# A change to a kernel

A Trainium2 kernel in Tile. Each change is traced through the code before it is run; then its result is given, and at the end why.

## The inputs

From the reference program:

~~~python
D_MODEL = 1024
BATCH = 1
SEQ = 512
DEPTH = 2
N_EVEN = (DEPTH + 1) // 2
N_ODD = DEPTH // 2
GRID_W = 64
CONV_DIM = 512
CONV_WIDTH = 31
SSM_DIM = 512
SSM_GROUP = 16
SSM_GROUPS = SSM_DIM // SSM_GROUP
SSM_STATE = 64
MIX_DIM = CONV_DIM + SSM_DIM
AB_IN_DIM = 2 * CONV_DIM + SSM_DIM
NA_HEADS = 16
NA_HEAD_DIM = D_MODEL // NA_HEADS
NA_WIN_ROWS = 8
NA_WIN_COLS = 16
FFN_DIM = -(-(8 * D_MODEL) // (3 * 256)) * 256
NORM_EPS = 1e-6
LN_EPS = 1e-5
MASK_VALUE = -1e30
kernel_name = 'hybrid_conv_s5_natten_encoder'
~~~

The reference program's inputs, by name, type and shape:

~~~text
x: float32 [1, 512, 1024]
mix_norm: float32 [2, 1024]
ffn_norm: float32 [2, 1024]
ffn_w_gate: float32 [2, 1024, 2816]
ffn_w_up: float32 [2, 1024, 2816]
ffn_w_down: float32 [2, 2816, 1024]
ab_w_in: float32 [1, 1024, 1536]
conv_w: float32 [1, 31, 512]
conv_b: float32 [1, 512]
conv_ln_g: float32 [1, 512]
conv_ln_b: float32 [1, 512]
ssm_lambda_re: float32 [1, 2, 32, 64]
ssm_lambda_im: float32 [1, 2, 32, 64]
ssm_log_step: float32 [1, 2, 32]
ssm_b_re: float32 [1, 2, 32, 64, 16]
ssm_b_im: float32 [1, 2, 32, 64, 16]
ssm_c_re: float32 [1, 2, 32, 16, 64]
ssm_c_im: float32 [1, 2, 32, 16, 64]
ssm_d: float32 [1, 512]
ssm_glu_w: float32 [1, 512, 512]
ssm_glu_b: float32 [1, 512]
ab_w_out: float32 [1, 1024, 1024]
na_w_qkv: float32 [1, 1024, 3072]
na_q_norm: float32 [1, 64]
na_k_norm: float32 [1, 64]
na_rpb: float32 [1, 16, 15, 31]
na_w_out: float32 [1, 1024, 1024]
~~~

## The kernel

This version passes the check below. Parts that the changes do not touch are left out, as marked.

~~~python
from collections import deque
from contextlib import ExitStack
import concourse.bass as bass
import concourse.tile as tile
from concourse import mybir
from concourse._compat import with_exitstack
from concourse.masks import make_identity
F32 = mybir.dt.float32
F32R = mybir.dt.float32r
I32 = mybir.dt.int32
AF = mybir.ActivationFunctionType
ALU = mybir.AluOpType
AX = mybir.AxisListType
PSUM = bass.MemoryType.PSUM
DRAM = bass.MemoryType.DRAM
# ... lines 16 to 21 stand in the diff
LNA, MAH = (1, 3, 5), (0, 1, 2)
KW, VW = 64, 64
ZT, ZC = 500, -1000
MIDS = (2, 0, 3, 1)
P = 128
D = 1024
KD = 8
S = 512
NF = 22
G = 32
# ... lines 32 to 44 left out
class Weights:
    RAW, HL = 3, 3
    def __init__(self, nc, pool, aps, whole=0):
# ... lines 48 to 50 left out
        self.on_pool, self.charge = (), None
    def load(self):
# ... lines 53 to 56 left out
        a, b = ap.shape[1], ap.shape[2]
        t = self.pool.tile([P, a, b], F32, tag="wraw", name="wraw", bufs=self.RAW)
# ... lines 59 to 61 left out
    def split(self):
# ... lines 63 to 72 left out
        hi = self.pool.tile(list(raw.shape), F32R, tag="whi", name="whi", bufs=self.HL)
        lo = self.pool.tile(list(raw.shape), F32R, tag="wlo", name="wlo", bufs=self.HL)
        self.nc.scalar.activation(out=hi, in_=raw, func=AF.Copy)
        eng = self.nc.gpsimd if i in self.on_pool else self.nc.vector
        eng.tensor_tensor(out=lo, in0=raw, in1=hi.bitcast(F32), op=ALU.subtract)
        if eng is self.nc.vector and self.charge is not None:
            self.charge(1200)
# ... lines 80 to 82 left out
    def next(self):
        i = self.pos
        while self.n_hl <= i:
            self.split()
        self.pos += 1
        return self.hl.pop(i)
    def ahead(self):
        if self.hold:
            while self.n_raw < self.pos + self.RAW:
                self.load()
            return
        while self.n_hl < min(self.pos + self.HL - 1, len(self.aps)):
            self.split()
@with_exitstack
def tile_hybrid_encoder(ctx, tc, x, mix_norm, ffn_norm, ffn_w_gate, ffn_w_up, ffn_w_down,
# ... lines 98 to 102 left out
    V, A, PE, PL = nc.vector, nc.scalar, nc.tensor, nc.gpsimd
# ... lines 104 to 136 left out
    const = ctx.enter_context(tc.tile_pool(name="const", bufs=1))
    xp = ctx.enter_context(tc.tile_pool(name="xp", bufs=1))
    wp = ctx.enter_context(tc.tile_pool(name="wp", bufs=1))
    sm = ctx.enter_context(tc.tile_pool(name="sm", bufs=1))
    dr = ctx.enter_context(tc.tile_pool(name="dr", bufs=1, space=DRAM))
    ctx.enter_context(tc.manual_schedule())
    NIN = 12
    W = Weights(nc, wp, seq, NIN)
    psp = ctx.enter_context(tc.tile_pool(name="psp", bufs=1, space=PSUM))
    def psa(name="psa"):
        return psp.tile([P, 512], F32, tag="a", name=name, bufs=4)
    def psb(name="psb"):
        return psp.tile([P, 512], F32, tag="b", name=name, bufs=4)
# ... lines 150 to 161 left out
    def tmp(shape, tag, bufs=2, dt=F32):
        return sm.tile(shape, dt, tag=tag, name=tag, bufs=bufs)
# ... lines 164 to 174 left out
    def rsqrt(v, n, add, scale):
        a = tmp([P, n], "rs_a")
        i1 = tmp([P, n], "rs_i1", dt=I32)
        i2 = tmp([P, n], "rs_i2", dt=I32)
        y = tmp([P, n], "rs_y", bufs=3)
        t = tmp([P, n], "rs_t")
        V.tensor_scalar(out=a, in0=v, scalar1=scale, scalar2=add, op0=ALU.mult, op1=ALU.add)
        V.tensor_scalar(out=i1, in0=a.bitcast(I32), scalar1=1, scalar2=None,
                        op0=ALU.logical_shift_right)
        V.tensor_scalar(out=i2, in0=i1, scalar1=-1.0, scalar2=1597463007.0,
                        op0=ALU.mult, op1=ALU.add)
# ... lines 186 to 192 left out
    def bcast(r, half=False):
        ps = psb("bc")
        for j in range(4):
            dg = tmp([P, P], "diag")
            V.tensor_scalar(out=dg, in0=ident, scalar1=r[:, j:j + 1], scalar2=None, op0=ALU.mult)
            PE.matmul(out=ps[:, j * P:(j + 1) * P], lhsT=ones, rhs=dg, start=True, stop=True)
        b = tmp([P, S], "rstdB", bufs=1)
        A.activation(out=b, in_=ps, func=AF.Copy)
        return b
    def split_x(src, gain, hi, lo):
        A.activation(out=hi, in_=src, func=AF.Copy, scale=gain)
        V.scalar_tensor_tensor(out=lo, in0=src, scalar=gain, in1=hi.bitcast(F32),
                               op0=ALU.mult, op1=ALU.subtract)
    class Ssq:
        def __init__(self):
            self.acc = None
        def add(self, xt):
            sq = tmp([P, S], "sq")
            A.activation(out=sq, in_=xt, func=AF.Square)
            if self.acc is None:
                self.acc = sq
            else:
                acc = tmp([P, S], "sqacc")
                V.tensor_tensor(out=acc, in0=self.acc, in1=sq, op=ALU.add)
# ... lines 217 to 225 left out
    class Background:
# ... lines 227 to 229 left out
        def add(self, gen, lane=None):
            self.jobs.append((gen, lane))
            return gen
        def step(self):
# ... lines 234 to 237 left out
            try:
                self.credit -= next(self.jobs[self.turn][0])
            except StopIteration:
                self.jobs.pop(self.turn)
        def tick(self, ns):
            self.credit = min(self.credit, CAP) + ns * self.share
            while self.credit > 0 and (self.jobs or self.fill):
                if self.jobs:
                    self.step()
                else:
                    self.step_fill()
        def step_fill(self):
            try:
                self.credit -= next(self.fill[0])
            except StopIteration:
                self.fill.pop(0)
        def charge(self, ns):
            self.credit -= ns
        def finish(self, gen):
            while any(g is gen for g, _ in self.jobs):
                self.step()
            while any(g is gen for g in self.fill):
                self.step_fill()
    bgV = Background(1.0)
    W.charge = bgV.charge
    def tick(ns):
        bgV.tick(ns)
    def cost(n, rate=0.96):
        return 75.0 + n / rate
    mixp = ctx.enter_context(ExitStack())
    mp = mixp.enter_context(tc.tile_pool(name="mp", bufs=1))
    early = ExitStack()
# ... lines 270 to 278 stand in the diff
        for v in shape[1:]:
            n *= v
        half[0] ^= 1
        t = work[:, half[0], 0:n]
        if len(shape) == 3:
            return t.rearrange("p (a b) -> p a b", a=shape[1])
        return t.rearrange("p (a b c) -> p a b c", a=shape[1], b=shape[2])
    vecs = pt([NROW, P], "vecs", ep)
    work = pt([P, 2, 512], "work", ep)
    AC = pt([P, G, NCH + 4], "AC")
# ... lines 289 to 291 left out
    un = half_xgl[:, 0].rearrange("p (g j c) -> p g j c", g=G, j=4)
    ppb = half_xgl[:, 1].rearrange("p (s q g n) -> p s q g n", s=2, q=2, g=4)
    lam = pt([96, 2, 64], "lam", ep)
    lst = pt([96, 2], "lst", ep)
    cwn = ep.tile([TAPS, 4, P], F32, tag="vt", name="cwn", bufs=2)
    xn, xpair = [], []
    xr = x[0].rearrange("(k t) d -> t k d", t=LCH)
    def load_x(j):
        if j % 2 == 0:
            xpair.append(pt([P, 2, D], ("U", "an")[j // 2]))
# ... lines 302 to 305 left out
    def load_vec(eng, r0, src):
        v = src.rearrange("l (k p) -> (l k) p", p=P)
        eng.dma_start(out=vecs[r0:r0 + v.shape[0]], in_=v)
# ... lines 309 to 314 left out
    A.activation(out=un[:, 0, 0], in_=ones[:, 0:16], func=AF.Silu)
    for _ in range(3):
        W.load()
    phases = [pt([P, 3, 256], "phase0", ep), xp.tile([P, 3, 256], F32, tag="x8", name="phase1")]
    braw = [phases[0].rearrange("p q n -> p (q n)")[:, 0:512].rearrange("p (g c) -> p g c", c=16),
            pt([P, G, 16], "braw1", ep)]
    for r, src in ((0, ssm_b_re), (1, ssm_b_im)):
        for d in range(2):
            nc.sync.dma_start(out=braw[r][64 * d:64 * d + 64], in_=src[0, d].rearrange("g n c -> n g c"))
# ... lines 324 to 330 left out
    cnat = wp.tile([P, 2, 4, 2, 64], F32, tag="wlo", name="cnat", bufs=3)
# ... lines 332 to 334 left out
    dcol = pt([P, G], "dcol", ep)
    PL.memset(dcol, 0.0)
    PL.dma_start(out=dcol[112:128], in_=ssm_d[0].rearrange("(g c) -> c g", g=G))
    dmask = pt([P, 16], "dmask", ep)
    PL.affine_select(out=dmask, in_=ones[:, 0:16], pattern=[[-1, 16]], compare_op=ALU.is_equal,
                     fill=0.0, base=-112, channel_multiplier=1)
    wpad = pt([P, 4, WPAD], "wpad")
    wv = pt([P, G, NLAG], "wv")
    mask16 = pt([P, 16], "mask16")
    pair = wpad.rearrange("p t s -> p (t s)")[:, 0:P]
    PL.memset(wpad, 0.0)
    wd = dr.tile([512, WPAD], F32, name="wd")
    CB = [pt([P, 2, 4, 2, 16], f"CB{i}", ep) for i in range(2)]
# ... lines 348 to 361 stand in the diff
        return ep.tile([P, n], F32, tag=f"pg{n}_{pc[0]}", name="pg")
    def tt(o, a, b, op):
        V.tensor_tensor(out=o, in0=a, in1=b, op=op)
        return cost(o.free_size())
# ... lines 366 to 372 left out
        V.scalar_tensor_tensor(out=o, in0=a, scalar=s, in1=b, op0=op0, op1=op1)
        return cost(o.free_size())
    def g_exp(o, v, w):
        tp = pbt([P, 5, w])
# ... lines 377 to 379 left out
        yield ts(n, t, MAGIC, None, ALU.subtract, None)
# ... lines 381 to 388 left out
    def g_sincos(si, co, th, w):
        tp = pbt([P, 5, w])
        t, r, z, s, c = (tp[:, i] for i in range(5))
        yield ts(t, th, 0.15915494309189535, MAGIC, ALU.mult, ALU.add)
        yield ts(t, t, MAGIC, None, ALU.subtract, None)
# ... lines 394 to 397 left out
        yield tt(z, r, r, ALU.mult)
# ... lines 399 to 407 left out
        yield tt(s, s, s, ALU.mult)
        yield ts(co, s, -2.0, 1.0, ALU.mult, ALU.add)
    def g_cmul(o_r, o_i, ar, ai, br, bi, t1, t2):
        yield tt(t1, ar, br, ALU.mult)
        yield tt(t2, ai, bi, ALU.mult)
        yield tt(o_r, t1, t2, ALU.subtract)
        yield tt(t1, ar, bi, ALU.mult)
        yield tt(t2, ai, br, ALU.mult)
        yield tt(o_i, t1, t2, ALU.add)
    def g_lockstep(*gens):
        gens = list(gens)
        while gens:
            for g in list(gens):
                try:
                    yield next(g)
                except StopIteration:
                    gens.remove(g)
    def g_params():
        lr, li = par[:, 0], par[:, 1]
        dt = pg()
        th, si, co = (pg(3 * G).rearrange("p (a g) -> p a g", a=3) for _ in range(3))
        x1 = pg(2 * G).rearrange("p (a g) -> p a g", a=2)
        yield from g_exp(dt, par[:, 2], G)
        yield tt(x1[:, 0], lr, dt, ALU.mult)
        yield tt(th[:, 0], li, dt, ALU.mult)
# ... lines 433 to 435 left out
        yield from g_lockstep(g_exp(*(v.rearrange("p a g -> p (a g)") for v in (m8, x1)), 2 * G),
                              g_sincos(*(v.rearrange("p a g -> p (a g)") for v in (si, co, th)), 3 * G))
        V.memset(pw[:, 0, 0], 1.0)
        V.memset(pw[:, 1, 0], 0.0)
        ar, ai = pw[:, 0, 1], pw[:, 1, 1]
        yield tt(ar, m8[:, 0], co[:, 0], ALU.mult)
        yield tt(ai, m8[:, 0], si[:, 0], ALU.mult)
        V.memset(et[:, 0, 0], 1.0)
        V.memset(et[:, 1, 0], 0.0)
        V.tensor_copy(out=et[:, 0, 1], in_=co[:, 1:3])
        V.tensor_copy(out=et[:, 1, 1], in_=si[:, 1:3])
        t1, t2, den, cr, ci, pr = (pg() for _ in range(6))
        t3, t4 = pg(), pg()
        u1, u2 = (pg(4 * G).rearrange("p (e g) -> p e g", e=4) for _ in range(2))
        def g_coef():
            yield tt(den, lr, lr, ALU.mult)
            yield tt(t1, li, li, ALU.mult)
            yield ts(pr, ar, 1.0, None, ALU.subtract, None)
            yield tt(den, den, t1, ALU.add)
            yield tt(t1, pr, lr, ALU.mult)
            yield tt(t2, ai, li, ALU.mult)
            V.reciprocal(out=den, in_=den)
            yield 280
            yield tt(t3, ai, lr, ALU.mult)
            yield tt(t4, pr, li, ALU.mult)
            yield tt(t1, t1, t2, ALU.add)
            yield tt(t3, t3, t4, ALU.subtract)
            yield tt(cr, t1, den, ALU.mult)
            yield tt(ci, t3, den, ALU.mult)
        def g_pow():
            for base, n in ((1, 1), (2, 2), (4, 4)):
                sh = [P, n, G]
                br, bi = (pw[:, q, base].unsqueeze(1).to_broadcast(sh) for q in range(2))
                yield from g_cmul(pw[:, 0, base + 1:base + 1 + n], pw[:, 1, base + 1:base + 1 + n],
                                  pw[:, 0, 1:1 + n], pw[:, 1, 1:1 + n], br, bi, u1[:, 0:n], u2[:, 0:n])
# ... lines 471 to 487 stand in the diff
        for base, n in ((1, 1), (2, 2), (4, 3)):
            br, bi = (v[:, base].unsqueeze(1).to_broadcast([P, n, 2 * G]) for v in ev)
# ... lines 490 to 513 stand in the diff
    V.tensor_copy(out=par, in_=pp0[:, 0:96].rearrange("p (a g) -> p a g", a=3))
    ps = psb("vec0")
    PE.transpose(out=ps[:, 0:16], in_=vecs[0:16], identity=ident[0:16, 0:16])
    A.activation(out=col[:, 0:16], in_=ps[:, 0:16], func=AF.Copy)
# ... lines 518 to 524 stand in the diff
    for j in range(4):
        for k in range(KD):
            PE.transpose(out=pxs[k][:, j * P:(j + 1) * P], in_=xn[j][:, k * P:(k + 1) * P], identity=ident)
    for k in range(KD):
        t = xtile("xT")
        A.activation(out=xg[:, k], in_=pxs[k], func=AF.Copy, scale=col[:, R_MIX0 + k:R_MIX0 + k + 1])
        A.activation(out=t, in_=pxs[k], func=AF.Copy)
        xT.append(t)
    kd = dr.tile([8, 16, 1024], F32, name="kd")
    kf = half_xgl[:, 0, 0:1024].rearrange("p (d g c) -> p d g c", d=2, g=G)
    def piece_t(i):
        for q in range(2):
            ps = psb("P")
            for g in range(4):
                PE.transpose(out=ps[:, g * P:(g + 1) * P],
                             in_=PB[i][:, q, g].rearrange("p b c -> p (b c)"), identity=ident)
            A.activation(out=ppb[:, i % 2, q], in_=ps.rearrange("p (g n) -> p g n", g=4), func=AF.Copy)
    def make_cb(i):
# ... lines 543 to 549 stand in the diff
        pk = psb("K")
        for g in range(4):
            for q in range(2):
                w = pb[:, q, g].rearrange("p b c -> p (b c)")
                for c in range(0, P, KW):
                    PE.matmul(out=pk[c:c + KW, g * 32:g * 32 + 32], lhsT=w[:, c:c + KW],
                              rhs=cb[:, q, g].rearrange("p d c -> p (d c)"),
                              start=(q == 0), stop=(q == 1))
        A.activation(out=kf[:, :, g0:g0 + 4],
                     in_=pk[:, 0:128].rearrange("p (g d c) -> p d g c", g=4, d=2), func=AF.Copy)
    pu = [psa("u") for _ in range(4)]
    for i in range(4):
        w = W.next()
        W.ahead()
        if i == 0:
            ss = tmp([P, 4], "hrs", 1)
# ... lines 566 to 568 left out
        for kk in range(2):
            k = 2 * i + kk
            for j in range(4):
                c = slice(j * P, (j + 1) * P)
                PE.matmul(out=pu[j], lhsT=xg[:, k, c], rhs=w[:, kk], start=(k == 0), stop=(k == 7))
        if i == 1:
# ... lines 575 to 580 stand in the diff
            ps = psb("vec")
            PE.transpose(out=ps[:, 0:NROW], in_=vecs, identity=ident[0:NROW, 0:NROW])
            for t in range(4):
                PE.transpose(out=ps[:, 64 + t * TAPS:64 + (t + 1) * TAPS], in_=cwn[:, t],
                             identity=ident[0:TAPS, 0:TAPS])
            A.activation(out=col[:, 16:NROW], in_=ps[:, 16:NROW], func=AF.Copy)
            A.activation(out=wpad[:, :, 8:8 + TAPS],
                         in_=ps[:, 64:64 + 4 * TAPS].rearrange("p (t j) -> p t j", t=4), func=AF.Copy)
            nc.sync.dma_start(out=wd.rearrange("(t p) s -> p t s", t=4), in_=wpad)
            wdb = wd[:, :]
            for t in range(LCH):
                p0 = 64 * (t % 2) + 16 * (t // 2)
                nc.sync.dma_start(out=wv[p0:p0 + 16],
                                  in_=bass.AP(tensor=wdb.tensor, offset=wdb.offset + t,
                                              ap=[[WPAD, 16], [16 * WPAD, G], [1, NLAG]]))
            A.activation(out=hgb, in_=col[:, R_GB:R_GB + 4], func=AF.Copy, scale=0.5)
        if i == 2:
            for r in range(2):
                ps = psb("ct")
# ... lines 600 to 607 stand in the diff
            for v, q, r, sg in ((0, 0, 0, 1.0), (0, 1, 1, 1.0), (1, 0, 1, -1.0), (1, 1, 0, 1.0)):
                A.activation(out=low[v][:, :, :, q], in_=et[:, r, :, 0].rearrange("p e g -> p g e"), func=AF.Copy,
                             scale=sg)
    for j in range(4):
# ... lines 612 to 614 left out
        else:
            A.activation(out=un[:, :, j], in_=v, func=AF.Copy, scale=rs0[:, j:j + 1])
    an = pt([P, G, 4, 16], "an")
    def proj(gate):
        po_ = [psa("zg" if gate else "za") for _ in range(4)]
        for i in range(4):
            w = W.next()
            W.ahead()
            order = [(kk, j) for j in range(4) for kk in range(2)]
            if i == 3 and not gate:
                bgV.credit = ZC
            for kk, j in order if i == 3 else sorted(order):
                k = 2 * i + kk
                c = slice(j * P, (j + 1) * P)
                PE.matmul(out=po_[j], lhsT=xg[:, k, c], rhs=w[:, kk], start=(k == 0), stop=(k == 7))
                if k == 7:
                    v = po_[j].rearrange("p (g c) -> p g c", c=16)
                    z = an[:, :, j]
                    if gate:
                        A.activation(out=z, in_=v, func=AF.Tanh, scale=hrs[:, j:j + 1])
                        A.activation(out=z, in_=z, func=AF.Identity, scale=hrs[:, j:j + 1],
                                     bias=hrs[:, j:j + 1])
                    else:
                        V.tensor_tensor(out=z, in0=z, in1=v, op=ALU.mult)
                        bgV.charge(610)
                tick(ZT if i == 3 and not gate else 650)
                yield 1
    def g_proj():
        yield from proj(True)
        yield from proj(False)
    proj_all = g_proj()
    tca = pt([P, 2, 2, 2, 16, NLAG], "tca")
# ... lines 647 to 649 left out
    def g_tc(n):
# ... lines 651 to 653 left out
        for c in range(16):
            A.activation(out=t[:, :, :, c], in_=wvs[:, :, n:n + 2], func=AF.Copy, scale=mask16[:, c:c + 1])
            yield 1
    def make_tc(n):
        if n != TCV:
            for _ in g_tc(n):
                pass
            return
        t = slots[n // 2 % 3]
        for i in range(2):
            tcs[n + i] = t[:, :, i]
# ... lines 665 to 670 stand in the diff
    def heavy(n):
        for _ in range(n):
            if next(proj_all, 0) == 0:
                return
    U = pt([P, G, NCH], "U")
    def to_chunks(src, dst):
        tick(2000)
        for b in range(4):
            for t2 in range(2):
                h = slice(64 * t2, 64 * t2 + 64)
# ... lines 681 to 685 left out
                A.activation(out=dst[h, b * 8:b * 8 + 8], in_=ps[0:64].rearrange("p (g k) -> p g k", g=8),
                             func=AF.Copy)
    S2 = pt([P, 2, G, NCH], "S2")
    PL.memset(S2[0:64, :, :, 0:1], 0.0)
    PL.memset(S2[64:128, :, :, NCH - 1:NCH], 0.0)
    decays = tmp([P, 2, 4, NCH], "rstdB", 1)
    PL.memset(decays[:, :, :, 0:1], 0.0)
    vin, phase, states = {}, {}, {}
    def run(*gens):
        for g in gens:
            for _ in g:
                pass
    def g_turn(i):
        e = phases[i % 2]
        phase[i] = e
        sh = [P, 4, 8, 16]
        gs = slice(4 * i, 4 * i + 4)
        w = [pbt(sh) for _ in range(2)]
        for r in range(2):
            high = et[:, r, :, 1, gs].rearrange("p e g -> p g e").unsqueeze(3).to_broadcast(sh)
            lo = low[r][:, gs].rearrange("p g b q -> p g (b q)").unsqueeze(2).to_broadcast(sh)
            yield tt(w[r], high, lo, ALU.mult)
        yield tt(e[:, 1:3].rearrange("p q (n b) -> p n b q", b=8),
                 w[0].rearrange("p g a (b q) -> p (g a) b q", q=2),
                 w[1].rearrange("p g a (b q) -> p (g a) b q", q=2), ALU.add)
    def scan_tables(i):
        e = phase[i]
        A.activation(out=e[:, 0], in_=e[:, 2], func=AF.Copy, scale=-1.0)
        A.activation(out=decays[:, i % 2, :, 1:], in_=m8[:, 1, 4 * i:4 * i + 4].unsqueeze(2).to_broadcast([P, 4, NCH - 1]),
                     func=AF.Copy)
    def g_scan(i):
        gs = slice(4 * i, 4 * i + 4)
        e = phase.pop(i)
        v, dk = vin.pop(i), decays[:, i % 2]
        m = work.rearrange("p o (q n) -> p o q n", q=2)
        z = tmp([P, 2, 256], "sqacc")
        def rows_of(first, do, dq):
            s0 = e[:, first]
            return bass.AP(tensor=s0.tensor, offset=s0.offset, ap=[list(s0.ap[0]), [256 * do, 2], [256 * dq, 2], [1, 256]])
        yield tt(m, rows_of(1, -1, 1), v.unsqueeze(1).to_broadcast([P, 2, 2, 256]), ALU.mult)
        yield tt(v, m[:, :, 0], m[:, :, 1], ALU.add)
        for q in range(2):
            V.tensor_tensor_scan(out=z[:, q], data0=dk.rearrange("p g k -> p (g k)"), data1=v[:, q],
                                 initial=0.0, op0=ALU.mult, op1=ALU.add)
# ... lines 730 to 736 stand in the diff
        sv = v.rearrange("p q (g k) -> p q g k", k=NCH)[:, :, :, 0:NCH - 1]
        yield tt(sv, mv[:, :, 0], mv[:, :, 1], ALU.add)
        states[i] = sv
    def put_states(i):
        gs = slice(4 * i, 4 * i + 4)
        sv = states.pop(i)
        A.activation(out=S2[0:64, :, gs, 1:NCH], in_=sv[0:64], func=AF.Copy)
        A.activation(out=S2[64:128, :, gs, NCH - 2::-1], in_=sv[64:128], func=AF.Copy)
    def piece_v(i):
        g0 = 4 * i
        pp = ppb[:, i % 2]
        pv = psb("v")
        for q in range(2):
            for g in range(4):
                for c in range(0, P, VW):
                    PE.matmul(out=pv[c:c + VW, (q * 4 + g) * 64:(q * 4 + g + 1) * 64], lhsT=pp[:, q, g, c:c + VW],
                              rhs=U[:, g0 + g] if c == 0 else U[:, g0 + g, ::-1], start=True, stop=True)
        v = ep.tile([P, 2, 256], F32, tag="vt", name="vt", bufs=2)
        A.activation(out=v, in_=pv.rearrange("p (q n) -> p q n", q=2), func=AF.Copy)
        vin[i] = v
    piece_t(1)
    to_chunks(un, U)
    piece_k(0)
    piece_k(1)
# ... lines 761 to 774 stand in the diff
            piece_k(i + 2)
        if i + 4 < NPC:
            make_cb(i + 4)
        heavy(HV[1])
        if i + 1 < NPC:
# ... lines 780 to 787 stand in the diff
            make_pb(i + 4)
        if i == 1:
            V.tensor_tensor(out=gqk, in0=col[:, R_QK:R_QK + 1], in1=col[:, R_QK + 1:R_QK + 2], op=ALU.mult)
            V.tensor_reduce(out=mask16, in_=ident.rearrange("p (b c) -> p c b", c=16), axis=AX.X, op=ALU.add)
        if i > 1:
            for _ in range(6):
                next(tc_early, 0)
# ... lines 795 to 807 stand in the diff
        return bass.AP(tensor=base.tensor, offset=base.offset + slot0 // 2 * 16 * 1024 + slot0 % 2 * 512,
                       ap=[[1024, 16 * nj]] + ([[16 * 1024, pairs]] if pairs > 1 else []) + [[1, run]])
    kfr = kf.rearrange("p d g c -> p d (g c)")
    for t2 in range(2):
# ... lines 812 to 815 left out
    T = xp.tile([P, LCH, G, 16], F32, tag="xgl", name="T")
    T2 = T.rearrange("p (m o) g c -> p m o (g c)", o=2)
    nc.sync.dma_start(out=T[0:64].rearrange("p (m o) g c -> p m (o g c)", o=2), in_=kd_ap(0, 4, 4, 1024))
    for o in range(2):
        nc.sync.dma_start(out=T2[64:128, :, o], in_=kd_ap(1 + o, 4, 4))
    heavy(100)
# ... lines 822 to 839 stand in the diff
        nc.sync.dma_start(out=cbB[64 * h:64 * h + 64],
                          in_=bass.AP(tensor=src.tensor, offset=src.offset, ap=[[0, 64], [1, 256]]))
    job_q = {(i, hf): g_q(i, hf) for i, hf in ((0, 0), (2, 0), (0, 1), (2, 1), (1, 0), (3, 0), (1, 1), (3, 1))}
    bgV.fill += job_q.values()
    for _ in tc_early:
        pass
    slots.append(xp.tile([P, 2, 2, 16, NLAG], F32, tag="xgh", name="tcb"))
    tick(1000)
    make_tc(4)
    yc = pt([P, LCH, 16, 16], "an")
    lns = tmp([P, 4, LCH], "lns", 1)
    for b in range(4):
        ps = psa("conv")
        for gi in range(4):
            n = 4 * b + gi
            t = tcs.pop(n)
            for l in range(5):
                for h in range(2):
                    PE.matmul(out=ps[64 * h:64 * h + 64, gi * P:gi * P + P],
                              lhsT=AC[:, 16 * h + n, l:l + NCH],
                              rhs=t[:, h, :, 8 * l:8 * l + 8],
# ... lines 861 to 867 stand in the diff
        V.tensor_reduce(out=lns[:, b], in_=yc[:, :, gs].rearrange("p t g c -> p t (g c)"), axis=AX.X, op=ALU.add)
        bgV.charge(1200)
    yn = xp.tile([P, LCH, 16, 16], F32, tag="xgh", name="yn")
    def out_y(i, hq, between=None):
        for key in ((i, hq), (i + 2, hq)):
            if key in job_q:
                bgV.finish(job_q[key])
        ps = psb("y")
        for gi in range(4):
            if gi == 2 and between is not None:
                between()
            gs = [h * 16 + i * 8 + hq * 4 + gi for h in range(2)]
            o = [ps[64 * h:64 * h + 64, gi * P:(gi + 1) * P] for h in range(2)]
            for h, g in enumerate(gs):
                PE.matmul(out=o[h], lhsT=U[:, g], rhs=T[:, :, g], start=True, stop=False)
# ... lines 883 to 889 stand in the diff
    GC = 0.7978845608028654
    yg = pt([P, 4, S], "AC")
    def out_t(ct):
        ps = psb("yT")
        chan(yn, ct, ps)
        A.activation(out=yg[:, ct], in_=ps, func=AF.Copy)
    def g_gelu(ct):
        y = yg[:, ct]
        z = tmp([P, S], "sq")
        w = tmp([P, S], "sqacc")
        A.activation(out=z, in_=y, func=AF.Square)
        yield 1
        V.scalar_tensor_tensor(out=w, in0=z, scalar=1.0 / 0.044715, in1=y, op0=ALU.add, op1=ALU.mult)
        yield 1
        A.activation(out=w, in_=w, func=AF.Tanh, scale=0.044715 * GC)
        yield 1
        V.scalar_tensor_tensor(out=y, in0=w, scalar=1.0, in1=y, op0=ALU.add, op1=ALU.mult)
        yield 1
        A.activation(out=ygh[:, ct], in_=y, func=AF.Copy)
        yield 1
        V.tensor_tensor(out=ygl[:, ct], in0=y, in1=ygh[:, ct].bitcast(F32), op=ALU.subtract)
    def gelu(*cts):
        for _ in g_lockstep(*(g_gelu(ct) for ct in cts)):
            pass
    lnt = {}
    def ln_mean():
        ps = psa("mean")
# ... lines 917 to 919 left out
        q = tmp([P, LCH], "lnq", 1)
        for t0 in (0, 4):
            V.tensor_tensor(out=yv[:, t0:t0 + 4], in0=yv[:, t0:t0 + 4],
                            in1=ps[:, t0:t0 + 4].unsqueeze(2).to_broadcast([P, 4, 256]), op=ALU.subtract)
            for t in range(t0, t0 + 4):
                d = tmp([P, 256], "diag")
                A.activation(out=d, in_=yv[:, t], func=AF.Square, accum_out=q[:, t:t + 1])
        lnt["q"] = q
    def ln_scale():
        ps = psa("var")
        PE.matmul(out=ps[:, 0:LCH], lhsT=pair, rhs=lnt["q"], start=True, stop=True)
        r = rsqrt(ps[:, 0:LCH], LCH, 1e-5, 1.0)
        for t in range(LCH):
            if t in LNA:
                A.activation(out=yc[:, t], in_=yc[:, t], func=AF.Copy, scale=r[:, t:t + 1])
            else:
                V.tensor_scalar(out=yc[:, t], in0=yc[:, t], scalar1=r[:, t:t + 1], scalar2=None, op0=ALU.mult)
    def chan(src, ct, ps):
        h = slice(64 * (ct // 2), 64 * (ct // 2) + 64)
        gg = (ct % 2) * 8
# ... lines 940 to 942 left out
    def mix_tile(n):
        return lp.tile([P, 4, S], F32R, tag="Q", name=n, bufs=4)
    def out_a(ct):
        ps = psa("cT")
        chan(yc, ct, ps)
        y = tmp([P, S], ("sq", "sqacc")[ct % 2])
        A.activation(out=y, in_=ps, func=AF.Silu, scale=col[:, R_LG + ct:R_LG + ct + 1],
                     bias=col[:, R_LB + ct:R_LB + ct + 1])
        if ct in MAH:
            V.tensor_copy(out=mah[:, ct], in_=y)
        else:
# ... lines 954 to 973 stand in the diff
        W.ahead()
        for mi in range(2):
            m = 2 * p + mi
            if first:
                po[m] = ps_of("wo")
            c = slice(mi * P, mi * P + P)
# ... lines 980 to 988 left out
    for p2 in range(2):
        wh, wl = W.next()
        W.ahead()
        for mi in range(2):
            m = 2 * p2 + mi
            ps = psb("glu")
            for k in (0, 2, 1, 3):
                c = slice(mi * P, mi * P + P)
                mm3(ps, wh[:, k, c], wl[:, k, c], ygh[:, k], ygl[:, k], k == 0, k == 3)
            z = tmp([P, S], "sq")
            A.activation(out=z, in_=ps, func=AF.Tanh, scale=0.25, bias=hgb[:, m:m + 1])
            V.scalar_tensor_tensor(out=z, in0=z, scalar=1.0, in1=yg[:, m], op0=ALU.add, op1=ALU.mult)
            A.activation(out=mbh[:, m], in_=z, func=AF.Copy, scale=0.25)
            V.scalar_tensor_tensor(out=mbl[:, m], in0=z, scalar=0.25, in1=mbh[:, m].bitcast(F32),
                                   op0=ALU.mult, op1=ALU.subtract)
# ... lines 1004 to 1008 left out
        V.tensor_tensor(out=t, in0=po[m], in1=xT[m], op=ALU.add)
# ... lines 1010 to 1019 left out
    def ffn_up(fp, xh, xl, ssq):
        gh = fp.tile([P, NF, S], F32R, tag="gh", name="gh")
        gl = fp.tile([P, NF, S], F32R, tag="gl", name="gl")
        for m in range(NF):
            pz, pu = psa("gate"), psa("up")
            for o in (pz, pu):
                wh, wl = W.next()
                W.ahead()
# ... lines 1028 to 1033 left out
            z = fp.tile([P, S], F32, tag="fz", name="fz", bufs=2)
            u = fp.tile([P, S], F32, tag="fu", name="fu", bufs=2)
# ... lines 1036 to 1039 left out
            A.activation(out=gh[:, m], in_=u, func=AF.Copy)
            V.tensor_tensor(out=gl[:, m], in0=u, in1=gh[:, m].bitcast(F32), op=ALU.subtract)
        return gh, gl
    fstack = ExitStack()
    fp = fstack.enter_context(tc.tile_pool(name="fp", bufs=1))
# ... lines 1045 to 1048 left out
    dims = dict(t=8, r=8, c=8)
    for m in range(KD):
        ps = psa("dn")
        for a, b in ((0, 8), (8, 16), (16, 22)):
            wh, wl = W.next()
            W.ahead()
# ... lines 1055 to 1057 left out
        V.tensor_tensor(out=t.rearrange("p (c t r) -> p t r c", **dims),
                        in0=ps.rearrange("p (t r c) -> p t r c", **dims),
                        in1=x1[m].rearrange("p (t r c) -> p t r c", **dims), op=ALU.add)
# ... lines 1061 to 1065 left out
    ap_ = at.enter_context(tc.tile_pool(name="ap", bufs=1))
    qh, ql, kh, kl = (ap_.tile([P, KD, S], F32R, tag=n, name=n) for n in ("qh", "ql", "kh", "kl"))
    vt = ap_.tile([P, 4, D], F32, tag="vt", name="vt")
    rp = tmp([P, 8, 31], "diag")
# ... lines 1070 to 1072 left out
    tb2 = tmp([P, 31, 8], "diag")
    tb1 = tmp([P, 47, 8], "rstdB", 1)
    A.activation(out=tb2, in_=rp.rearrange("p r c -> p c r"), func=AF.Copy, scale=8.0)
    PL.memset(tb1, MASK8)
    A.activation(out=tb1[:, 15:31], in_=tb2[:, 7:23], func=AF.Copy)
    mask8 = tmp([P, 8, 64], "sq")
    PL.memset(mask8, MASK8)
    bd = dr.tile([P, 16, 640], F32, name="bd")
    def put(m0, n, c0, run, src, step, first):
        flat = src.rearrange("p c r -> p (c r)")
        f = flat[:, first:first + 1]
        nc.sync.dma_start(out=bd[:, m0:m0 + n, c0:c0 + run],
                          in_=bass.AP(tensor=f.tensor, offset=f.offset, ap=[list(f.ap[0]), [step, n], [1, run]]))
# ... lines 1086 to 1088 left out
    def ring(name, dt=F32):
        return ap_.tile([P, S], dt, tag="ring", name=name, bufs=6)
    def edges(src, alloc):
        parts = []
        for i in range(2):
            t = alloc("xe", F32R).rearrange("p (k c) -> p k c", k=4)
            for c0, s0 in ((0, 0), (64, 448)):
                A.activation(out=t[:, :, c0:c0 + 64],
                             in_=src[:, 4 * i:4 * i + 4, s0:s0 + 64].bitcast(F32), func=AF.Copy)
# ... lines 1098 to 1102 left out
    def qk_norm(qs, ssh, cg):
        r = rsqrt(ssh.rearrange("p j h -> p (j h)"), 32, 1e-6, 1.0 / 64)
        for j in range(4):
            v = qs[j].rearrange("p (h e) -> p h e", h=8)
            V.tensor_tensor(out=v, in0=v,
                            in1=r[:, j * 8:j * 8 + 8].unsqueeze(2).to_broadcast([P, 8, 64]), op=ALU.mult)
    def qk_post(qs, ssh, cg, psx):
        isq = cg < 2
        for hp in range(4):
# ... lines 1112 to 1115 left out
            if isq:
                pv = ps.rearrange("p (a l r) -> p a r l", l=16, r=8)[:, :, :, ::-1]
                hv, lv = (t[:, i].rearrange("p (a r l) -> p a r l", l=16, r=8) for t in (qh, ql))
                A.activation(out=hv, in_=pv, func=AF.Copy)
                V.tensor_tensor(out=lv, in0=pv, in1=hv.bitcast(F32), op=ALU.subtract)
# ... lines 1121 to 1128 left out
    def load_bias(hp):
        bt = ap_.tile([P, 2, 640], F32, tag="bt", name="bt", bufs=2)
# ... lines 1131 to 1134 left out
    def scores(u):
# ... lines 1136 to 1140 left out
        sl = [slice(64 * e, 64 * e + 64) for e in range(2)]
        ps = [sbank[(2 * u + e) % 4] for e in range(2)]
        c = slice(j * P, (j + 1) * P)
        kc = slice(k0, k0 + nk)
# ... lines 1145 to 1149 left out
        mn = tmp([P, 2], "mn", 4)
        sm_ = tmp([P, 2], "sm", 4)
        for e in range(2):
            x_ = e_t[:, e, 0:nk]
            V.tensor_tensor_reduce(out=x_, in0=ps[e][:, 0:nk],
                                   in1=bias[hp][:, e, BOFF[j]:BOFF[j] + nk], scale=-0.125,
                                   scalar=3.0e38, op0=ALU.add, op1=ALU.min, accum_out=mn[:, e:e + 1])
            A.activation(out=x_, in_=x_, func=AF.Exp, scale=-1.0,
                         bias=mn[:, e:e + 1], accum_out=sm_[:, e:e + 1])
        prob[u] = e_t, sm_
    def normalize(u):
        e_t, sm_ = prob[u]
        nk = NKEY[units[u][1]]
        ri = tmp([P, 2], "ri", 4)
        V.reciprocal(out=ri, in_=sm_)
# ... lines 1165 to 1167 left out
    def transp(u):
        hp, j = units[u]
        e_t, _ = prob.pop(u)
        ps = tbank[u % 2].rearrange("p (b e q) -> p b e q", b=2, e=2)
        pt_ = tmp([P, 2, 2, P], "sq")
# ... lines 1173 to 1175 left out
        if j in (1, 2):
            A.activation(out=pt_, in_=ps, func=AF.Copy)
# ... lines 1178 to 1181 left out
    def values(u):
        hp, j = units[u]
        pt_ = pts.pop(u)
        o = obank[hp % 2]
        for b, (c0, n, kt, p0) in enumerate(BLK[j]):
            for e in range(2):
                hc = (2 * hp + e) * 64
                PE.matmul(out=o[64 * e:64 * e + 64, j * P:(j + 1) * P], lhsT=vt[p0:p0 + n, kt, hc:hc + 64],
                          rhs=pt_[p0:p0 + n, b, e], start=(b == 0), stop=(b == 1))
        if j == 3:
            ov = o.rearrange("p (a r l) -> p a l r", l=16, r=8)[:, :, ::-1]
            hv, lv = (m_[:, hp].rearrange("p (a l r) -> p a l r", l=16, r=8) for m_ in (qh, ql))
            V.tensor_copy(out=hv, in_=ov)
            V.tensor_tensor(out=lv, in0=ov, in1=hv.bitcast(F32), op=ALU.subtract)
    for n, cg in enumerate(QKV_ORDER):
# ... lines 1197 to 1200 left out
        pq = [(psa if n % 2 == 0 else psb)("qkv") for _ in range(4)]
        for i in range(4):
            wh, wl = W.next()
            W.ahead()
# ... lines 1205 to 1208 left out
            if n == 5 and i == 0:
                A.activation(out=tmp([P, 2], "sm", 4), in_=ones[:, 0:2], func=AF.Exp)
            if n == 5 and i == 3:
                sbank += [psa("s") for _ in range(4)]
# ... lines 1213 to 1235 left out
        if rst is None:
            rst = rsqrt(s2.columns(NAT + [[(0, 0, 64), (64, 448, 64)]] + [[(0, a, P)] for a, _ in VSP]),
                        8, 1e-6, 1.0 / D)
        if isv:
            for j in range(4):
                A.activation(out=vt[:, j, (cg - 4) * 512:(cg - 3) * 512], in_=pq[j], func=AF.Copy,
                             scale=rst[:, 4 + j:5 + j])
        else:
            ssh = tmp([P, 4, 8], "ssh")
            qs = []
            for j in range(4):
                t = ring("qs")
                A.activation(out=t, in_=pq[j], func=AF.Copy, scale=rst[:, j:j + 1])
                sq = tmp([P, S], "sq")
                A.activation(out=sq, in_=t, func=AF.Square)
                V.tensor_reduce(out=ssh[:, j], in_=sq.rearrange("p (h e) -> p h e", h=8),
# ... lines 1252 to 1254 left out
    tbank += [psb("t") for _ in range(2)]
    obank += [psb("o") for _ in range(2)]
# ... lines 1257 to 1260 left out
    pw_ = {}
    def out_proj(m, k0, k1):
        if k0 == 0:
            pw_[m] = W.next() + (psa("wo"),)
            W.ahead()
        wh, wl, ps = pw_[m]
# ... lines 1267 to 1271 left out
        V.tensor_tensor(out=t, in0=ps, in1=t, op=ALU.add)
# ... lines 1273 to 1275 left out
    for s in range(2, NU + LV):
# ... lines 1277 to 1282 left out
        if 0 <= s - LV < NU:
            values(s - LV)
# ... lines 1285 to 1297 left out
    fp = fstack.enter_context(tc.tile_pool(name="fp1", bufs=1))
    gh, gl = ffn_up(fp, xh, xl, s3)
    xn3 = {}
    for h in range(2):
        for j in range(4):
# ... lines 1303 to 1306 left out
            t = fp.tile([P, 512], F32, tag="xn3", name="xn3", bufs=4)
            V.tensor_copy(out=t, in_=ps)
            xn3[h, j] = t
        pd = [psa("dn") for _ in range(4)]
        for i in range(NF // 2):
            wh, wl = W.next()
            W.ahead()
# ... lines 1314 to 1316 left out
            for kk, j in steps:
                k = 2 * i + kk
                c = slice(j * P, (j + 1) * P)
# ... lines 1320 to 1332 left out
def kernel(**inputs):
# ... lines 1334 to 1336 left out
    from concourse import mybir as _mybir
# ... lines 1338 to 1350 left out
~~~

## The check

Each version is built for the chip and then run in the instruction-level simulator with its race detector on. The run must end, and the outputs must be finite and agree with the reference within bounds. A version can fail by a data race, a semaphore race, a deadlock, NaN or inf, wrong values, a read of memory that it has not written, or a refusal by the build. The simulator fills memory that was never written with NaN and refuses most reads of bytes that still belong to an earlier tile. Tile gives a tile its slot at its first write; tiles of one tag take their slots in the order in which the code first writes them, while other ready work may be reordered; a deadlock over slots is found when the kernel is built. The race detector takes semaphore waits and drains, with what follows from them, as order. Queue order serves between TensorE's matmuls and transposes, except in the row-tile case below; on another engine it does not order a compute instruction's write after an earlier compute instruction's read, whatever the distance. It also counts as data races, when nothing orders them, two engines on one PSUM bank and 32-partition quadrant, reads included; two matmuls from different row tiles of one tiling mode into one bank and quadrant; and two Pool instructions in which different Q7 cores both read or both write the same 16 partitions, the cores being counted from each operand's start partition. A wait on an engine's compute instruction covers its earlier compute instructions. Most reads of SBUF or PSUM bytes last written under another tensor's name are refused, padding included.

## Change 1, to the kernel above

~~~diff
--- before.py
+++ after.py
@@ -16,6 +16,7 @@
 QKV_ORDER = (0, 2, 1, 3, 4, 5)
 CAP = 3000.0
 HV = (4, 4)
+TCONV = 1900
 TCV = 10
 QN, QT = 0, 2
 LN, LT, LV = 1, 4, 6
@@ -270,9 +271,6 @@
     ep = early.enter_context(tc.tile_pool(name="ep", bufs=1))
     def pt(shape, name, pool=None, dt=F32):
         return (pool or mp).tile(shape, dt, tag=name, name=name)
-    def big4(shape, i):
-        tag = ("whi", "wlo")[i % 2]
-        return wp.tile(shape, F32, tag=tag, name="pb", bufs=3)
     half = [0]
     def pbt(shape):
         n = 1
@@ -348,14 +346,14 @@
     for t in CB:
         PL.memset(t, 0.0)
     par = pt([P, 3, G], "par", ep)
-    CT = pt([P, 2, G, 16], "CT")
+    CT = pt([P, 8, 2, 4, 16], "CT")
     pw = pt([P, 2, 9, G], "pw", ep)
-    pwP = pt([P, 2, 8, G], "pwP", ep)
-    pwQ = pt([P, 2, 8, G], "pwQ")
+    pwP = pt([P, 2, G, 8], "pwP", ep)
+    pwQ = pt([P, 2, G, 8], "pwQ")
     et = pt([P, 2, 8, 2, G], "et", ep)
     m8 = pt([P, 2, G], "mag", ep)
     low = [tmp([P, G, 8, 2], "sq") for _ in range(2)]
-    bbar = [pt([P, G, 16], "bbar", ep), braw[1]]
+    bb, bbs, CTs = (wp.tile([P, 8, 2, 4, 16], F32, tag="wlo", name=n, bufs=3) for n in ("bb", "bbs", "CTs"))
     pc = [0]
     def pg(n=G):
         pc[0] += 1
@@ -471,17 +469,19 @@
         yield from g_lockstep(g_coef(), g_pow())
         f, b = slice(0, 64), slice(64, 128)
         for q in range(2):
-            V.tensor_copy(out=pwP[f, q].rearrange("p (t j) g -> p j t g", t=2),
+            V.tensor_copy(out=pwP[f, q].rearrange("p g (t j) -> p j t g", t=2),
                           in_=pw[f, q, 7::-1].rearrange("p (j t) g -> p j t g", t=2))
             yield cost(256)
-            V.tensor_copy(out=pwP[b, q].rearrange("p (t j) g -> p j t g", t=2),
+            V.tensor_copy(out=pwP[b, q].rearrange("p g (t j) -> p j t g", t=2),
                           in_=pw[b, q, 0:8].rearrange("p (j t) g -> p j t g", t=2))
             yield cost(256)
         yield from g_phase()
         sh = [P, G, 16]
         w1, w2 = pbt(sh), pbt(sh)
-        yield from g_cmul(bbar[0], bbar[1], cr.unsqueeze(2).to_broadcast(sh),
+        yield from g_cmul(bb[:, :, 0], bb[:, :, 1], cr.unsqueeze(2).to_broadcast(sh),
                           ci.unsqueeze(2).to_broadcast(sh), braw[0], braw[1], w1, w2)
+        A.activation(out=bbs[:, :, 0], in_=bb[:, :, 1], func=AF.Copy, scale=-1.0)
+        A.activation(out=bbs[:, :, 1], in_=bb[:, :, 0], func=AF.Copy)
     def g_phase():
         w1, w2 = pbt([P, 4, 2 * G]), pbt([P, 4, 2 * G])
         ev = [et[:, q].rearrange("p e a g -> p e (a g)") for q in range(2)]
@@ -490,24 +490,21 @@
             yield from g_cmul(ev[0][:, base + 1:base + 1 + n], ev[1][:, base + 1:base + 1 + n],
                               ev[0][:, 1:1 + n], ev[1][:, 1:1 + n], br, bi, w1[:, 0:n], w2[:, 0:n])
     NPC = 8
-    PB, PBS = {}, [P, 4, 8, 16]
-    def pb_parts(i):
-        g0 = i * 4
-        sh = [P, 4, 8, 16]
-        return [pwP[:, q, :, g0:g0 + 4].rearrange("p b g -> p g b").unsqueeze(3).to_broadcast(sh)
-                for q in range(2)] + [bbar[q][:, g0:g0 + 4].unsqueeze(2).to_broadcast(sh) for q in range(2)]
+    PB = {}
+    def fused(o, w, pw_, i, c, cs):
+        wr, wi = (pw_[:, q, 4 * i:4 * i + 4].rearrange("p g t -> p (g t)").unsqueeze(2).unsqueeze(1)
+                  .to_broadcast([P, 2, 32, 16]) for q in range(2))
+        v, vs = (a[:, i].rearrange("p q g c -> p (q g) c").unsqueeze(2).to_broadcast([P, 8, 8, 16])
+                 for a in (c, cs))
+        of = o.rearrange("p q g t c -> p (q g t c)")
+        sh = dict(a=8, t=8)
+        yield tt(of.rearrange("p (a t c) -> p a t c", **sh), wr, v, ALU.mult)
+        yield tt(w.rearrange("p (a t c) -> p a t c", **sh), wi, vs, ALU.mult)
+        yield tt(of, of, w, ALU.add)
     def make_pb(i):
-        PB[i] = big4([P, 2, 4, 8, 16], i)
-        for _ in g_pb(i):
+        PB[i] = wp.tile([P, 2, 4, 8, 16], F32, tag="whi", name="pb", bufs=3)
+        for _ in fused(PB[i], work.rearrange("p a b -> p (a b)"), pwP, i, bb, bbs):
             pass
-    def g_pb(i):
-        pb = PB[i]
-        wr, wi, br, bi = pb_parts(i)
-        for q, a, b, op in ((0, br, bi, ALU.subtract), (1, bi, br, ALU.add)):
-            w1, w2 = pbt(PBS), pbt(PBS)
-            yield tt(w1, wr, a, ALU.mult)
-            yield tt(w2, wi, b, ALU.mult)
-            yield tt(pb[:, q], w1, w2, op)
     V.tensor_copy(out=lam[64:96], in_=lst[64:96].unsqueeze(2).to_broadcast([32, 2, 64]))
     pp0 = psb("par")
     PE.transpose(out=pp0[:, 0:96], in_=lam.rearrange("p d n -> p (d n)"), identity=ident[0:96, 0:96])
@@ -518,7 +515,6 @@
     for g in (g_params(),):
         for _ in g:
             pass
-    make_pb(0)
     xT = []
     xg = xp.tile([P, KD, S], F32, tag="xgh", name="xg")
     pxs = [(psa if k < 4 else psb)("xT") for k in range(KD)]
@@ -543,7 +539,7 @@
         cb = CB[i % 2]
         for d in range(2):
             h = slice(64 * d, 64 * d + 64)
-            A.activation(out=cb[h, :, :, d], in_=CT[h, :, 4 * i:4 * i + 4], func=AF.Copy)
+            A.activation(out=cb[h, :, :, d], in_=CT[h, i], func=AF.Copy)
     def piece_k(i):
         g0 = 4 * i
         pb, cb = PB.pop(i), CB[i % 2]
@@ -575,6 +571,7 @@
             rs0 = rsqrt(ss, 4, 1e-6, 1.0 / D)
             hrs = tmp([P, 4], "hrs", 1)
             V.tensor_scalar(out=hrs, in0=rs0, scalar1=0.5, scalar2=None, op0=ALU.mult)
+            make_pb(0)
         if i == 1:
             make_pb(1)
             make_pb(2)
@@ -600,8 +597,10 @@
                 for t in range(4):
                     PE.transpose(out=ps[:, t * P:(t + 1) * P],
                                  in_=cnat[:, r, t].rearrange("p d n -> p (d n)"), identity=ident)
-                A.activation(out=CT[:, r], in_=ps.rearrange("p (g c) -> p g c", c=16), func=AF.Copy,
+                A.activation(out=CT[:, :, r], in_=ps.rearrange("p (i g c) -> p i g c", i=8, c=16), func=AF.Copy,
                              scale=-1.0 if r else 1.0)
+                A.activation(out=CTs[:, :, 1 - r], in_=ps.rearrange("p (i g c) -> p i g c", i=8, c=16), func=AF.Copy,
+                             scale=-1.0)
             make_cb(0)
             make_cb(1)
             piece_t(0)
@@ -665,6 +664,7 @@
             for h in range(2):
                 V.tensor_tensor(out=t[:, h, i], in0=wvs[:, h, n + i].unsqueeze(1).to_broadcast([P, 16, NLAG]),
                                 in1=mask16.unsqueeze(2).to_broadcast([P, 16, NLAG]), op=ALU.mult)
+        bgV.charge(3300)
     def g_tc_early():
         yield from g_tc(0)
         yield from g_tc(2)
@@ -730,7 +730,7 @@
             yield cost(256)
         yield tt(m, rows_of(1, 1, -1), z.unsqueeze(1).to_broadcast([P, 2, 2, 256]), ALU.mult)
         mv = m.rearrange("p o q (g k) -> p o q g k", k=NCH)[:, :, :, :, 0:NCH - 1]
-        if i == NPC - 1:
+        if i >= NPC - 2:
             yield tt(S2[0:64, :, gs, 1:NCH], mv[0:64, :, 0], mv[0:64, :, 1], ALU.add)
             yield tt(S2[64:128, :, gs, NCH - 2::-1], mv[64:128, :, 0], mv[64:128, :, 1], ALU.add)
             return
@@ -761,14 +761,22 @@
     make_cb(2)
     make_cb(3)
     run(g_turn(0))
+    run(g_turn(1))
     make_pb(3)
-    run(g_turn(1))
     scan_tables(0)
     tc_early = g_tc_early()
+    f, b = slice(0, 64), slice(64, 128)
+    for q in range(2):
+        A.activation(out=pwQ[b, q].rearrange("p g t -> p t g"), in_=pw[b, q, 1:9], func=AF.Copy)
+        A.activation(out=pwQ[f, q].rearrange("p g t -> p t g"), in_=pw[f, q, 8:0:-1], func=AF.Copy)
     for i in range(NPC):
-        if i > 1:
+        if 1 < i < NPC:
             put_states(i - 2)
         piece_v(i)
+        scan = g_scan(i)
+        if i == NPC - 1:
+            for _ in range(4):
+                next(scan)
         heavy(HV[0])
         if i + 2 < NPC:
             piece_t(i + 2)
@@ -780,8 +788,7 @@
             scan_tables(i + 1)
         else:
             to_chunks(an, AC[:, :, 2:NCH + 2])
-            put_states(i - 1)
-        run(g_scan(i))
+        run(scan)
         if i + 2 < NPC:
             run(g_turn(i + 2))
         if i + 4 < NPC:
@@ -795,13 +802,9 @@
     for h in range(2):
         PL.tensor_tensor(out=pair[:, 64 * h:64 * h + 64], in0=ident[:, 0:64], in1=ident[:, 64:128], op=ALU.add)
     PL.tensor_scalar(out=pair, in0=pair, scalar1=1.0 / 512, scalar2=1.0, op0=ALU.mult, op1=ALU.mult)
-    dm = pt([P, G, 16], "bbar", ep)
+    dm = pt([P, G, 16], "dm", ep)
     PL.tensor_tensor(out=dm, in0=dcol.unsqueeze(2).to_broadcast([P, G, 16]),
                      in1=dmask.unsqueeze(1).to_broadcast([P, G, 16]), op=ALU.mult)
-    f, b = slice(0, 64), slice(64, 128)
-    for q in range(2):
-        A.activation(out=pwQ[b, q], in_=pw[b, q, 1:9], func=AF.Copy)
-        A.activation(out=pwQ[f, q], in_=pw[f, q, 8:0:-1], func=AF.Copy)
     PL.tensor_tensor(out=kf[:, 0], in0=kf[:, 0], in1=dm, op=ALU.add)
     def kd_ap(slot0, nj, pairs=1, run=512):
         base = kd[:, :, :]
@@ -822,18 +825,10 @@
     W.hold = False
     early.close()
     lp = mixp.enter_context(tc.tile_pool(name="lp", bufs=1))
-    Q = {i: lp.tile([P, 2, 8, 8, 16], F32, tag="Q", name="Q", bufs=4) for i in (0, 2, 1, 3)}
+    Q = {i: lp.tile([P, 2, 2, 4, 8, 16], F32, tag="Q", name="Q", bufs=4) for i in (0, 2, 1, 3)}
+    wq = wp.tile([P, 1024], F32, tag="whi", name="wq", bufs=3)
     def g_q(i, hf):
-        g0 = 8 * i + 4 * hf
-        sh = [P, 4, 8, 16]
-        w = [tmp(sh, "sq") for _ in range(2)]
-        wr, wi = (pwQ[:, r, :, g0:g0 + 4].rearrange("p t g -> p g t").unsqueeze(3).to_broadcast(sh)
-                  for r in range(2))
-        cr, ci = (CT[:, r, g0:g0 + 4].unsqueeze(2).to_broadcast(sh) for r in range(2))
-        for o, a, b, op in ((0, cr, ci, ALU.add), (1, ci, cr, ALU.subtract)):
-            yield tt(w[0], wr, a, ALU.mult)
-            yield tt(w[1], wi, b, ALU.mult)
-            yield tt(Q[i][:, o, 4 * hf:4 * hf + 4], w[0], w[1], op)
+        yield from fused(Q[i][:, hf], wq, pwQ, 2 * i + hf, CT, CTs)
     cbB = tmp([P, 16, 16], "rstdB", 1)
     for h in range(2):
         src = conv_b[0, 256 * h:256 * h + 256]
@@ -861,7 +856,9 @@
                               start=(l == 0), stop=(l == 4))
             if n % 2 and n + 5 < 16:
                 make_tc(n + 5)
-            tick(2200)
+            tick(TCONV)
+        if b == 2:
+            W.ahead()
         gs = slice(4 * b, 4 * b + 4)
         V.tensor_tensor(out=yc[:, :, gs], in0=ps.rearrange("p (g c t) -> p t g c", g=4, t=LCH),
                         in1=cbB[:, gs].unsqueeze(1).to_broadcast([P, LCH, 4, 16]), op=ALU.add)
@@ -883,7 +880,7 @@
             for r in range(2):
                 for h, g in enumerate(gs):
                     PE.matmul(out=o[h], lhsT=S2[:, r, g],
-                              rhs=Q[g // 8][:, r, g % 8].rearrange("p t c -> p (t c)"),
+                              rhs=Q[g // 8][:, hq, r, gi].rearrange("p t c -> p (t c)"),
                               start=False, stop=(r == 1))
         A.activation(out=yn[:, :, i * 8 + hq * 4:i * 8 + hq * 4 + 4],
                      in_=ps.rearrange("p (g t c) -> p t g c", g=4, t=LCH), func=AF.Copy)
@@ -954,20 +951,19 @@
             A.activation(out=mah[:, ct], in_=y, func=AF.Copy)
         V.tensor_tensor(out=mal[:, ct], in0=y, in1=mah[:, ct].bitcast(F32), op=ALU.subtract)
     out_y(0, 0)
+    bgV.finish(job_q[1, 0])
     ln_mean()
     out_y(0, 1)
-    for j in job_q.values():
-        bgV.finish(j)
-    W.ahead()
-    out_y(1, 0, ln_scale)
+    out_y(1, 0)
     out_y(1, 1)
+    ln_scale()
     ygs = mp.tile([P, 2, 4, S], F32R, tag="S2", name="ygs")
     ygh, ygl = ygs[:, 0], ygs[:, 1]
     mah, mal = mix_tile("mah"), mix_tile("mal")
+    for ct in (0, 2, 1, 3):
+        out_t(ct)
     for ct in range(4):
         out_a(ct)
-    for ct in (0, 2, 1, 3):
-        out_t(ct)
     po = {}
     def out_half(p, mh, ml, first, ps_of=None):
         wh, wl = W.next()
~~~

### Trace

1. Hunks in order.
- `TCONV = 1900`: pacing constant only.
- `big4` goes; all `PB` tiles move to tag "whi".
- `CT` becomes [P,8,2,4,16]; `pwP` and `pwQ` become [P,2,G,8]; `bbar` goes; `bb, bbs, CTs` join tag "wlo" (3 slots, shared with `cnat`).
- The `pwP` copies use the new layout. `g_cmul` writes `bb`, and two ScalarE copies fill `bbs`.
- `fused` replaces `pb_parts`/`g_pb`, with all of `work` as scratch.
- `make_pb(0)` moves under `if i == 1`.
- `make_cb` indexes `CT[h, i]`; the "ct" evacuation also writes `CTs`.
- `bgV.charge(3300)` is added in `make_tc`.
- `g_scan` writes S2 directly for i >= 6.
- The loop head: `g_turn(1)` earlier, `pwQ` copies moved up, four early `next(scan)` at i = 7, `put_states(i - 1)` removed.
- `dm` gets its own tag.
- Q becomes [P,2,2,4,8,16]; `wq` takes a "whi" slot; `g_q` calls `fused`.
- `W.ahead()` moves to conv b == 2.
- `out_y` indexes the new Q; the tail order changes (finishes, `ln_scale`, `out_t` before `out_a`).

2. "wlo": four tiles in three slots. First writes in code order are `cnat` (load lines left out), `bb` (VectorE), `bbs` (ScalarE), then `CTs` at i == 2. `CTs[:, :, 1 - r]` at r = 0 needs the slot of `cnat`, whose last reads are the r = 1 transposes, later in the code. Does that close a cycle? The ScalarE write at r = 0 waits for the r = 1 transposes on TensorE. These need `cnat`, `ident` and a "b" bank.

3. Bank count: tag "b" gets par, vec0, four xT, vec, ct(r=0), ct(r=1). With four slots, ct(r=1) follows xT tiles whose two ScalarE readers stand well ahead of the `CTs` write. TensorE therefore never waits for the blocked ScalarE instruction: the transposes run, `cnat` is released, `CTs` is written. No cycle. Ready work on the other engines can go ahead of a tile waiting for its slot.

4. Later "wlo" users. `bb` and `bbs` are last read in `make_pb(7)`, at i = 3 of the piece loop. `CTs` is read by `fused` in `g_q` until the jobs finish. `W.ahead()` at b == 2 stops at `self.pos + self.HL - 1`, so two splits: two lo tiles in the slots of `bb` and `bbs`, beside `CTs`. The third split comes in the mix loop after `W.next()`, and by then `out_y(1, 1)` has finished the last job. Three slots suffice.

5. "whi". `make_pb(0)`, (1), (2) fill three slots at i == 1. `make_pb(3)` follows `piece_k(0)` and `piece_k(1)`, which read and pop tiles 0 and 1; `piece_t(0)` and `piece_t(1)` are earlier too. In the loop, i = 0: `piece_k(2)` precedes `make_pb(4)`; i = 3: `piece_k(5)` precedes `make_pb(7)`. At most three live. Then `wq` plus two hi tiles makes three, whichever is first written earlier. No early reader of PB[0] remains: its first is `piece_t(0)` at i == 2.

6. Values of `fused`. Output order is (q g t c). `wr` is [P,1,32,1] broadcast to [P,2,32,16]: index (g t) contiguous in the new `pwP`, repeated over q and c. `v` is [P,8,1,16] broadcast to [P,8,8,16]: (q g), repeated over t. Both walk 1024 elements in the output's order. Signs: `bbs` = (-bi, br) gives wr·br − wi·bi and wr·bi + wi·br, as before. `CTs[0]` = −ps1 = ci and `CTs[1]` = −ps0 = −cr give wr·cr + wi·ci and wr·ci − wi·cr, as before.

7. Operand legality. in0 is [P,2,32,16] and in1 and out are [P,8,8,16]: equal counts, unequal shapes. Likewise `bb[:, :, 0]` is [P,8,4,16] against w1 of [P,32,16]. The Trainium skill says an operand is one start address with step/count pairs and that written elements must match the destination pattern in number; 1024 = 1024 and 512 = 512. Each pattern has at most three free dims, within the three-dim patterns named for tensor_tensor. Whether the builder demands equal shapes is not printed. This stays open as the main risk of a refusal.

8. `pwQ` copies: out "p t g" is [64,8,32], in `pw[b, q, 1:9]` is [64,8,32]; `pw[f, q, 8:0:-1]` gives indices 8..1. `pw` is complete after `g_params`. `make_cb`: `cb[h, :, :, d]` and `CT[h, i]` are both [64,2,4,16]. `CT[:, :, r]` and the ps view are both [P,8,4,16]. The `pwP` copies use "p j t g" on both sides.

9. Scans. i = 2 puts states 0, i = 6 puts 4, i = 7 puts 5; 6 and 7 are now written directly, so all eight are covered. At i = 7 `vin[7]` was set by `piece_v(7)`, `phase[7]` by `g_turn(7)` at i = 5, decays by `scan_tables(7)` at i = 6. The four nexts are the product, the sum and two scans. Between them and `run(scan)` nothing writes `work`: `make_pb` and `g_turn` stop before index 8. The slot of "vt" for i = 7 is that of 5, read by `put_states(5)` just before, or that of 6, last read in `g_scan(6)`. For i = 2..6, `run(scan)` still precedes `run(g_turn(i + 2))`.

10. `work` as scratch: in `make_pb` w covers all 1024 elements; earlier views of it are consumed by VectorE operations already traced, and Tile supplies the semaphores. `bb` replaces the in-place use of `braw[1]`; `phases[0]`, which holds `braw[0]`, is overwritten by `g_turn(0)` only after `g_params`. `dm` takes as much as `bbar` did (2048 bytes), so the space stays. `wq` holds 1024 floats, as the pb tiles do.

11. Q reading: g = 16h + 8i + 4hq + gi, so g // 8 = 2h + i and (hq, gi) picks the group; `fused(Q[i][:, hf], ..., 2 * i + hf)` writes the same place. `out_y` finishes (i, hq) and (i+2, hq), so the four calls cover all eight jobs before `ygs` (tag S2) and the "Q" slots of `mah`/`mal` are written. `bgV.finish(job_q[1, 0])` ends whether or not the generator is still in `fill`.

12. Tail. `ln_scale` follows `ln_mean`, which set `lnt["q"]`, and precedes `out_a`, which reads the scaled `yc`. `out_t` reads `yn`, written by all four `out_y`, and fills `yg` in tag AC (8192 bytes), whose conv readers are earlier. `f, b` are now bound before the loop, and no printed top-level line rebinds them before the old place.

13. Weighing: no race, stale read or wrong index was found. The riskiest new access is the `CTs` write into the slot of `cnat`; the r = 1 transposes, which depend on nothing behind that write, close it. The open point is unequal shapes of equal count, where a refusal by the build would be met first. The forecast is a pass.

Verdict before the run: it passes the check (chance of passing: 73 in 100).

### Result

The version passed the check. It also gave the right result on a Trainium2 chip.

## Why change 1 passed

A near version read memory that it had not written, or went out of bounds:

~~~text
RuntimeError: Attempt to read data for sbuf tensor S2_521 (id: 86) accessed memory that's partially uninitialized
~~~

From that version to this one:

~~~diff
--- before.py
+++ after.py
@@ -731,5 +731,5 @@
         yield tt(m, rows_of(1, 1, -1), z.unsqueeze(1).to_broadcast([P, 2, 2, 256]), ALU.mult)
         mv = m.rearrange("p o q (g k) -> p o q g k", k=NCH)[:, :, :, :, 0:NCH - 1]
-        if i == NPC - 1:
+        if i >= NPC - 2:
             yield tt(S2[0:64, :, gs, 1:NCH], mv[0:64, :, 0], mv[0:64, :, 1], ALU.add)
             yield tt(S2[64:128, :, gs, NCH - 2::-1], mv[64:128, :, 0], mv[64:128, :, 1], ALU.add)
~~~

The change removes `put_states(i - 1)`, which at i = 7 used to copy piece 6's states into `S2`. The loop head, `if 1 < i < NPC: put_states(i - 2)`, runs for i = 2 to 7 and so copies only pieces 0 to 5. Pieces 6 and 7 must therefore be written inside `g_scan`, and `if i >= NPC - 2:` does that with NPC = 8.

The near version kept `if i == NPC - 1:`. There, piece 6 took the other branch: it put its result in `sv`, set `states[6]`, and nothing popped it. `S2` for groups 24 to 27 then held only the edge columns that the two `PL.memset` lines clear. That agrees with the message, "sbuf tensor S2_521 ... partially uninitialized". The message names no reader; it is likely the `lhsT=S2[:, r, g]` matmul of `out_y(1, 0)`, where g = 16 + 8 + gi covers 24 to 27.

With the new condition both direct writes, `S2[0:64, :, gs, 1:NCH]` and `S2[64:128, :, gs, NCH - 2::-1]`, fill the rest for piece 6. The deciding rule, that most reads of unwritten memory are refused, this read of `S2` among them, comes from the check and the message; the index count comes from the code. On a chip the near version (not run there) would have used whatever bytes lay in that part of `S2`.

The trace in hindsight. The forecast was right. Step 9 decided it: states 0 to 5 are put by the loop, 6 and 7 directly, "so all eight are covered", and the near run bears this out. Step 13 nevertheless ranked the `CTs` write as the riskiest access, not `S2`. One part of step 9 is false: "For i = 2..6, `run(scan)` still precedes `run(g_turn(i + 2))`"; `if i + 2 < NPC` admits i up to 5, so i = 6 runs no turn. The pass settles step 7's doubt: the build accepts these `tensor_tensor` operands of equal count and unequal shape. Steps 2 to 4 rested partly on left-out lines (the `cnat` load, the body of `Weights`); the pass agrees with them without showing each link.

To carry over. When a change drops or shifts a call that copies staged results in a pipelined loop, list every index and find the one line that writes it to the final buffer, the last two pieces included.
